# A change to a kernel

A Trainium2 kernel in raw Bass. Each change is traced through the code before it is run; then its result is given, and at the end why.

## The inputs

From the reference program:

~~~python
D_MODEL = 1024
BATCH = 1
SEQ = 512
DEPTH = 2
DN_HEADS = 4
DN_DK = 128
DN_DV = 128
DN_CONV = 4
DN_CHUNK = 64
DN_WIDTH = DN_HEADS * DN_DV
POOL_WINDOWS = (2, 4, 8, 16)
POOL_GROUP = 128
POOL_WIDTH = POOL_GROUP * len(POOL_WINDOWS)
SA_HEADS = 4
SA_HEAD_DIM = 128
SA_WIDTH = SA_HEADS * SA_HEAD_DIM
IDX_HEADS = 4
IDX_DIM = 64
TOPK_MAX = 256
Q_BLOCK = 128
ROPE_THETA = 10000.0
NORM_EPS = 1e-6
N_BRANCH = 3
BRANCH_WIDTH = 512
SPLIT_SIZES = (DN_WIDTH, DN_WIDTH, DN_WIDTH, DN_WIDTH, DN_HEADS, DN_HEADS,
               POOL_WIDTH, POOL_WIDTH,
               SA_WIDTH, SA_WIDTH, SA_WIDTH, SA_WIDTH, IDX_HEADS * IDX_DIM, IDX_DIM, IDX_HEADS,
               N_BRANCH * D_MODEL)
IN_WIDTH = sum(SPLIT_SIZES)
DEPTH_2 = 1
N_HEADS = 8
N_KV = 2
HEAD_DIM = 64
HPG = N_HEADS // N_KV
NSA_WIDTH = N_HEADS * HEAD_DIM
KV_WIDTH = N_KV * HEAD_DIM
ROPE_DIM = HEAD_DIM // 4
ROPE_THETA_2 = 500000.0
CMP_BLOCK = 32
CMP_STRIDE = 16
SLC_BLOCK = 64
N_SLC = 16
WINDOW = 512
def setup_inputs(seed=0):
    out = dict(first_inputs(seed))
    for name, value in second_inputs(seed + 1).items():
        if name != "x":
            out[name + "_2"] = value
    return out
def setup_inputs(seed=0):
    import zlib
    import numpy as np
    out = dict(_drawn_inputs(seed))
    spreads = {}
    factors = {'gate_b': 8.0,
     'dn_onorm': 5.524,
     'q_norm': 8.0,
     'k_norm': 8.0,
     'norm1_w_2': 8.0,
     'q_norm_w_2': 8.0,
     'k_norm_w_2': 21.816,
     'phi_k_pos_2': 64.0,
     'phi_v_pos_2': 194.68,
     'conv_b_2': 11.097,
     'lru_ba_2': 64.0,
     'lru_bx_2': 47.536,
     'norm2_w_2': 19.763}
    for name, (base, spread) in spreads.items():
        noise = np.random.default_rng([zlib.crc32(name.encode()), seed]).standard_normal(out[name].shape)
        drawn = base * np.exp(spread * noise) if base else spread * noise
        out[name] = jnp.asarray(drawn.astype(out[name].dtype))
    for name, factor in factors.items():
        out[name] = (out[name] * factor).astype(out[name].dtype)
    return out
~~~

## The kernel

This version passes the check below. Parts that the changes do not touch are left out, as marked.

~~~python
import math
from contextlib import ExitStack
import numpy as np
import concourse.bass as bass
from concourse import mybir
F32 = mybir.dt.float32
F32R = mybir.dt.float32r
ACT = mybir.ActivationFunctionType
ALU = mybir.AluOpType
AXX = mybir.AxisListType.X
T = 512
D = 1024
# ... lines 13 to 76 left out
def pack_units(I):
# ... lines 78 to 84 left out
    for n, key in enumerate(keys):
# ... lines 86 to 122 left out
        elif kind == "f2":
            _, q, d, a = key
# ... lines 125 to 130 left out
        self.at, self.parts, self.n = {}, [], 0
# ... lines 132 to 134 left out
        self.at[name] = (self.n, self.n + a.shape[1])
# ... lines 136 to 143 left out
def constants():
# ... lines 145 to 148 left out
    c.add("mean", np.full((128, 128), 1.0 / 128.0))
# ... lines 150 to 191 left out
def column_names():
    at, n = {}, 0
# ... lines 194 to 198 left out
    sizes += [("nrmA", 8), ("nrmB", 8), ("qn2", 1), ("kn2", 3), ("qswap2", 1), ("kswap2", 3), ("conv2", 32), ("convb", 8), ("ba", 8),
              ("bx", 8), ("lam", 8), ("posk", 16), ("posv", 16)]
    for name, k in sizes:
        at[name] = (n, n + k)
        n += k
    return at, n
def pack_columns(I):
    at, n = column_names()
# ... lines 207 to 230 left out
    put("conv2", I["conv_w_2"][0].reshape(4, 8, 128).transpose(2, 1, 0).reshape(128, 32))
# ... lines 232 to 236 left out
    put("posv", I["phi_v_pos_2"][0].reshape(16, 128).T)
    return c
class Nothing:
    def then_inc(self, sem, n=1):
# ... lines 241 to 260 stand in the diff
    "dve_sums": "acc acc2 f_sq f_t",
}
SEM_OF = {step: name for name, steps in SHARED.items() for step in steps.split()}
class Counts:
    def __init__(self, nc, stack):
        self.nc, self.stack, self.counting = nc, stack, True
# ... lines 267 to 279 left out
    def sig(self, name, *key, by=1):
        s = self.sem(name)
        if not name.startswith("free"):
            of = SEM_OF.get(name, name)
            self.n[of] = self.n.get(of, 0) + by
            if self.counting:
                assert (name, key) not in self.value, (name, key)
                self.value[(name, key)] = self.n[of]
        if self.counting:
            assert (name, key) not in self.used, (name, key)
            self.used.add((name, key))
        assert (name, key) in self.value, (name, key)
        return s, by
    def dma(self, name, *key):
        return self.sig(name, *key, by=16)
    def at(self, name, *key):
        return (None, 0) if self.counting else (self.sem(name), self.value[(name, key)])
# ... lines 297 to 304 left out
    def wait_ge(self, sem, value):
        if self.e is not None and self.passed.get(sem.name, 0) < value:
            self.passed[sem.name] = value
            self.e.wait_ge(sem, value)
    def dma(self, out, in_):
        return NOTHING if self.e is None else self.e.dma_start(out, in_)
class Vec(Lane):
    def tt(self, out, a, b, op):
        return NOTHING if self.e is None else self.e.tensor_tensor(out, a, b, op)
# ... lines 314 to 321 left out
    def cp(self, out, a):
        return NOTHING if self.e is None else self.e.tensor_copy(out, a)
# ... lines 324 to 331 left out
    def addred(self, out, a, b, scale, init, red, acc):
        return NOTHING if self.e is None else self.e.tensor_tensor_reduce(out, a, b, scale, init, ALU.add, red, acc)
# ... lines 334 to 337 left out
class Act(Lane):
    both = False
    def act(self, out, a, func, scale=1.0, bias=None, acc=None):
        if self.e is None:
            return NOTHING
        if func == ACT.Ln and not self.both:
            self.e.preload_act_table_set("natural_log_exp_and_others")
        if func in (ACT.Ln, ACT.Tanh):
            self.both = func == ACT.Ln
        kw = {}
        if bias is not None:
            kw["bias"] = bias
        if acc is not None:
            kw["accum_out"] = acc
        return self.e.activation(out, a, func, scale=scale, **kw)
    def cp(self, out, a):
        return NOTHING if self.e is None else self.e.activation(out, a, ACT.Copy)
# ... lines 355 to 359 left out
    def mm(self, out, lhsT, rhs, start, stop, share=False):
        return NOTHING if self.e is None else self.e.matmul(out, lhsT, rhs, start=start, stop=stop, skip_group_check=share)
# ... lines 362 to 367 left out
    for _ in main:
# ... lines 369 to 400 left out
    for _ in range(n):
# ... lines 402 to 409 left out
def build(nc, units, consts, tabA, tabB, cols, poolw, lruw, phi1, phi2, x_in, x_out, cpack, apack, bpack):
# ... lines 411 to 417 left out
    names, _ = column_names()
    ctx = ExitStack()
    bk = Counts(nc, ctx)
    sig, dma, at, nth = bk.sig, bk.dma, bk.at, bk.nth
# ... lines 422 to 486 left out
    def sb(name, shape, dt=F32, stack=ctx):
        return stack.enter_context(nc.sbuf_tensor(name, shape, dt))
    banks = [ctx.enter_context(nc.psum_tensor(f"bank{i}", [128, 512], F32)) for i in range(8)]
# ... lines 490 to 496 left out
    tmp = [sb(f"tmp{i}", [128, T]) for i in range(4)]
# ... lines 498 to 501 left out
    nacc, nr = sb("nacc", [128, T]), sb("nr", [128, T])
# ... lines 503 to 506 left out
    pad = [pads[:, i, :] for i in range(2)]
# ... lines 508 to 510 left out
    qk_d = nc.dram_tensor("qk", [128, 8, T], F32).ap()
# ... lines 512 to 517 left out
    layer = []
    for l in range(2):
        L = Tiles()
        layer.append(L)
        xstack.close()
        lay, dn, dtmp, p3, p4 = ExitStack(), ExitStack(), ExitStack(), ExitStack(), ExitStack()
        L.yA = sb(f"yA{l}", [128, 4, T], stack=lay)
        L.bias3 = sb(f"bias{l}", [128, 256 + 384 + 512], stack=lay)
        L.wi = sb(f"wi{l}", [128, 4, 4], stack=lay)
        L.qi, L.ki = sb(f"qi{l}", [128, 2, T], stack=dn), sb(f"ki{l}", [128, T], stack=dn)
        L.rw = sb(f"rw{l}", [128, T], stack=dn)
        L.tpc = sb(f"tpc{l}", [128, 2, 4, 4], stack=dn)
        L.gcol = sb(f"gcol{l}", [128, 2, 4, 4], stack=dn)
        L.egl = sb(f"egl{l}", [128, 4, 4], stack=dn)
        L.qf, L.kf, L.vf = [sb(f"{n}f{l}", [128, 4, T], stack=dn) for n in "qkv"]
        L.hb2 = sb(f"hb{l}", [128, 24], stack=dn)
        L.aT = sb(f"aT{l}", [128, 4, 4, 128], stack=dtmp)
        L.lT = sb(f"lT{l}", [128, 4, 4, 128], stack=dtmp)
        L.kd = L.lT
        L.ik, L.iks = [L.lT[:, c, :, :].rearrange("p a b -> p (a b)") for c in range(2)]
        L.X0 = sb(f"X0{l}", [128, 4, 4, 128], stack=dtmp)
        L.vn, L.Sx = L.X0[:, 0, :, :], [L.X0[:, 1 + i, :, :] for i in range(2)]
        L.XT0 = sb(f"XT0{l}", [128, 4, 4, 128], stack=dtmp)
        L.Y = [sb(f"Y{e}{l}", [128, T], stack=dtmp) for e in range(2)]
        L.ER = sb(f"ER{l}", [128, 4, T], stack=dtmp)
        L.E, L.R = [L.ER[:, e, :] for e in range(2)], [L.ER[:, 2 + e, :] for e in range(2)]
        kv = sb(f"kv{l}", [128, 4, T], stack=dtmp)
        L.kb, L.vb = [kv[:, e, :] for e in range(2)], [kv[:, 2 + e, :] for e in range(2)]
        L.M, L.inv = kv[:, 0:2, :].rearrange("p a (j i) -> p (a j) i", i=32), kv[:, 2:4, :]
        L.X, L.XT = L.inv[:, 0, :].rearrange("p (i c) -> p i c", c=16), L.inv[:, 1, :].rearrange("p (c i) -> p c i", i=32)
        L.aa4 = L.E + L.R
        L.aa4k = [L.aT[:, c, :, :].rearrange("p a b -> p (a b)") for c in range(4)]
        L.m8s = sb(f"m8s{l}", [128, 8], stack=dtmp)
        L.scs = sb(f"scs{l}", [128, T], stack=dtmp)
# ... lines 552 to 557 stand in the diff
        sb(f"dr_index{l}", [128, 3, T], stack=dr)
        L.rwr = sb(f"rwr{l}", [128, T], F32R, stack=dr)
# ... lines 560 to 565 stand in the diff
        lr.close()
        L.Lx = [sb(f"Lx{l}{i}", [128, T], stack=p3) for i in range(3)]
        L.qs, L.ks = [sb(f"{n}{l}", [128, 4, T], stack=p3) for n in ("qs", "ks")]
        sb(f"gapa{l}", [128, 80], stack=p3)
        L.acc = sb(f"acc{l}", [128, 8, T], stack=p3)
        L.cdg = sb(f"cdg{l}", [128, 128], stack=p3)
        L.pw = sb(f"pw{l}", [128, 4, 128], stack=p3)
        L.m8 = sb(f"m8{l}", [128, 16], stack=p3)
        L.st2 = sb(f"stat{l}", [128, 8], stack=p3)
        L.gt = [sb(f"gt{l}0", [128, T], stack=p3)]
        sb(f"gapy{l}", [128, 104], stack=p3)
        L.yh, L.yl = [sb(f"{n}{l}", [128, 4, T], F32R, stack=p3) for n in ("yh", "yl")]
        L.vs, L.zc = [sb(f"{n}{l}", [128, 4, T], stack=p3) for n in ("vs", "zc")]
        L.Px = sb(f"Px{l}", [128, 5 * 384], stack=p3)
# ... lines 580 to 582 left out
        L.mh, L.ml = [sb(f"{n}{l}", [128, 8, T], F32R, stack=p4) for n in ("mh", "ml")]
# ... lines 584 to 639 left out
    xcs, rr, ii, aa, gy = [lt[0], nacc], lt[1], lt[2], lt[3], nr
    kept_tiles = [kept4[:, i, :] for i in range(4)] + [nacc, nr, tmp[0], tmp[1]]
# ... lines 642 to 653 left out
    ident, ones, mean, blk, eps = C("ident"), C("ones"), C("mean"), C("blk"), C("eps")
# ... lines 655 to 672 left out
    def quad_done(b, *key):
        return done(*key, 3) if b == 3 else at("quad", *key, b)
    def pass_done(k, *key):
        return done(*key, k // 2) if k % 2 else at("pass", *key, k)
# ... lines 677 to 683 stand in the diff
        return 3 - j if j < 4 else 2 + j % 2
    def gelu_bank(c):
        return 1 + 6 * (c % 2)
    tile_of = {what: i for i, what in enumerate(rows_and_gates())}
    def gate_bank(j):
        return tile_of["gate", j] % 2 if j >= 4 else j
    def row_bank(c):
        return tile_of["row", c] % 2
# ... lines 692 to 697 left out
    def tensor_program(e):
# ... lines 699 to 706 left out
        def bank(b, *key):
            if held[b]:
                pe.wait_ge(*at(f"free{b}", *held[b]))
            held[b] = key
            bk.turn(f"free{b}", *key)
            return banks[b][:]
# ... lines 713 to 777 left out
        def norm(w, frees):
            def total():
                pe.wait_ge(*at("consts"))
                pe.wait_ge(*at("nacc", w, 7))
                pe.mm(bank(7, "norm", w), ones, nacc[:], True, True).then_inc(*sig("norm_mm", w))
# ... lines 783 to 787 left out
        def front1(l):
            for _ in tile(("small", l), 4, ("small", l), f"n{l}"):
                pass
            for c in range(12):
                for _ in tile(("p", l, 128 * c), 4 + (c + 1) % 4, ("conv", l, c), f"n{l}"):
                    pass
        def proj(l):
# ... lines 795 to 802 stand in the diff
                for kind, i in rows_and_gates():
                    if kind == "row":
                        yield tile(("p", l, 3080 + 128 * i), row_bank(i), ("qk", l, i), g), row(i)
                    else:
                        yield tile(gate_key(l, i), gate_bank(i), ("gate", l, i), g), idle(1)
            yield from lagged(jobs())
        def sums(b, x, name, *key):
            o = bank(b, name, *key)
            for c, q in enumerate(Q4):
                t = pe.mm(o[q, :], ones[:, 0:32], x[c][:], True, True)
            t.then_inc(*sig(f"{name}_mm", *key))
        def spread(mix, name, *key):
            pe.wait_ge(*at("spreadr"))
            pe.wait_ge(*at(f"{name}_mix", *key))
            for c, q in enumerate(Q4):
                t = pe.mm(bank(4 + c, f"{name}_row", *key, c), spreadr[q, 0:1].broadcast_to([32, 128]), mix[q, :], True, True)
            t.then_inc(*sig(f"{name}_up", *key))
# ... lines 820 to 827 left out
        def delta(l):
            L, aa4 = layer[l], layer[l].aa4
            yield
            pe.wait_ge(*at("dn_sq", l, 0, 3))
            sums(4, aa4, "dn", l, 0)
            pe.wait_ge(*at("dn_sq", l, 1, 3))
            sums(5, L.aa4k, "dn", l, 1)
            yield
            yield
            spread(L.mix[0], "dn", l, 0)
            yield
            spread(L.mix[1], "dn", l, 1)
            yield
            yield
            o = bank(4, "tp", l)
# ... lines 843 to 846 left out
            t.then_inc(*sig("tp", l))
            yield
            o = bank(5, "gl", l)
            pe.wait_ge(*at("free4", "tp", l))
            pe.mm(o[:, 0:16], ident[:, 127:128].broadcast_to([128, 128]), L.tpc[:, 0, :, :], True, True).then_inc(*sig("gl", l))
            yield
            for n in range(5):
                if n in (0, 2):
                    pe.wait_ge(*at("pick"))
                    pe.wait_ge(*at("g_mix", l))
                    for m in (n, n + 1):
                        pe.mm(bank(4 + m % 2, "G", l, m), spreadr[R1, 1 + m:2 + m].broadcast_to([8, 128]), L.gx[R1, :], True, True).then_inc(*sig("h_g", l, m))
                if n > 0:
# ... lines 860 to 864 left out
                    blocks(o7, kT, lambda i: kT[:, sq4(i)]).then_inc(*sig("h_kk", l, h))
                yield
            yield from idle(INVERSE)
            def head(h, e):
# ... lines 869 to 873 left out
                blocks(o, flat(L.lT), lambda i: L.X0[:, h, i, :]).then_inc(*sig("h_w", l, h))
# ... lines 875 to 880 left out
                t.then_inc(*sig("h_kv", l, h))
                yield
                for n in range(3):
# ... lines 884 to 890 left out
                    t.then_inc(*sig("h_r", l, h, n))
# ... lines 892 to 894 left out
                pe.wait_ge(*at("free7", "vt", l, h))
# ... lines 896 to 898 left out
                t.then_inc(*sig("h_uw", l, h))
# ... lines 900 to 902 left out
            for n in range(4):
                if n > 0:
                    o = bank(4, "vn", l, n)
                    pe.wait_ge(*at("free6", "w", l, 3))
                    pe.wait_ge(*at("free7", "S", l, n - 1))
                    for h in range(4):
                        t = pe.mm(o[:, sq4(h)], L.kf[:, h, sq4(n)], L.Sx[(n - 1) % 2][:, h, :], True, True)
                    t.then_inc(*sig("sc_w", l, n))
                yield
                pe.wait_ge(*(at("free4", "vn", l, n) if n > 0 else at("vn0", l)))
                if n < 3:
# ... lines 914 to 916 left out
                    t.then_inc(*sig("sc_s", l, n))
# ... lines 918 to 923 left out
                t.then_inc(*sig("sc_o", l, n))
                yield
        def select(l):
            L = layer[l]
            for b in range(1, 4):
                nk = 128 * (b + 1)
                yield from idle(SELECT[b - 1])
                for p in range(2):
                    pe.wait_ge(*at("ki", l))
                    pe.wait_ge(*at("qi", l, p))
                    for e in range(2):
                        r = slice(64 * e, 64 * e + 64)
                        t = pe.mm(bank(2 + e, "sel", l, b, 2 * p + e)[:, 0:nk], L.qi[r, p, sq4(b)], L.ki[r, 0:nk], True, True)
# ... lines 937 to 940 left out
        def front3(l):
            L, g = layer[l], f"n{l}"
            for j in range(4):
# ... lines 944 to 956 left out
                if j == 0:
                    pe.wait_ge(*at("on_sq", l, 3))
                    sums(4, L.aa4, "on", l)
                if j == 2:
                    spread_parts(L.mix, "on", l)
# ... lines 962 to 967 stand in the diff
                o = bank(2, "pm", l, i)
                pe.wait_ge(*at("free1", "pl", l, i))
                pe.wait_ge(*at("p3_in", l, "ks"))
                pe.mm(o, L.pw[:, i, :], tmp[(3 * i + 2) % 4][:], True, True).then_inc(*sig("pl_mm", l, i))
# ... lines 972 to 980 left out
        def merge(l, n):
            L = layer[l]
# ... lines 983 to 994 left out
        def sparse(l):
            L, u = layer[l], blocks4
            yield from idle(8)
            for n in range(len(u) + 4):
# ... lines 999 to 1010 left out
                    for i in range(b + 1):
                        t = pe.tr(o[:, sq4(i)], L.Lxr[(n - 2) % 3][:, sq4(i)], identr[:])
                    t.then_inc(*sig("sp_t", l, n - 2))
                if n < len(u):
# ... lines 1015 to 1021 stand in the diff
            g = f"m{w}"
            quad((key[0] + "q",) + key[1:], [("x", w, b) for b in range(4)], lambda k: at("hl", g, k), xh, xl)
            for m in range(4, 8):
                n = take(*key, m)
# ... lines 1026 to 1029 left out
        def proj2():
            def query(c):
                yield
                pe.wait_ge(*at("q2_sq", c))
                pe.mm(bank(4, "q2_mm", c), blk, tmp[c % 2][:], True, True).then_inc(*sig("q2_mm", c))
            def key(j):
                yield
                pe.wait_ge(*at("k2_sq", j))
                pe.mm(bank(5, "k2_mm", j), blk, tmp[2 + j][:], True, True).then_inc(*sig("k2_mm", j))
# ... lines 1039 to 1097 left out
        def lru():
            def gates(c):
# ... lines 1100 to 1103 left out
                pe.mm(o3, lw[c % 2][:, 1, :], xcs[c % 2][:], True, True).then_inc(*sig("lru_mm", c))
# ... lines 1105 to 1147 left out
        def nsa():
            yield from idle(2)
            pe.wait_ge(*at("kcr"))
            pe.wait_ge(*at("q2r", 3))
# ... lines 1152 to 1195 left out
            for n in range(len(u) + 3):
# ... lines 1197 to 1202 left out
                if n < len(u):
                    b, j, c, w = u[n]
                    nk = 128 * (b + 1)
                    pe.wait_ge(*at("k2r", 1))
# ... lines 1207 to 1259 left out
        for _ in proj2():
# ... lines 1261 to 1267 left out
    def scalar_program(e):
        ac = Act(e)
# ... lines 1270 to 1286 left out
        def rnorm(out, src, b, ln_key, name, *key, scale=1.0):
            ac.act(out, src, ACT.Ln, scale, eps).then_inc(*sig(f"free{b}", *ln_key))
            ac.wait_ge(*at(f"free{b}", *ln_key))
            ac.act(out, out, ACT.Exp, -0.5).then_inc(*sig(name, *key))
        def raw_high(w, k):
            ac.act(raw[w][0][:, k, :], xts[w][:, k, :], ACT.Identity, K(norm_of[w], k), 0.0).then_inc(*sig("xh", w, k))
        def square(w, k):
            x = xts[w][:, k, :]
            if k == 0:
                ac.act(norm_sum(w)[:], x, ACT.Square, D ** -0.5).then_inc(*sig("sq", w, 0))
            else:
                if k > 4:
                    ac.wait_ge(*at("nacc", w, k - 4))
                ac.act(tmp[k % 4][:], x, ACT.Square, D ** -0.5).then_inc(*sig("sq", w, k))
        def norm(w):
            key, g = quads[w], feeds[w]
            rooted, split_k = False, 0
            for j in range(5):
# ... lines 1305 to 1308 left out
                if not rooted and 2 * j >= turn_of[w]:
                    ac.wait_ge(*at("norm_mm", w))
                    ac.act(nr[:], banks[7][:], ACT.Ln, 1.0, eps).then_inc(*sig("free7", "norm", w))
                    ac.wait_ge(*at("free7", "norm", w))
                    ac.act(banks[7][:], nr[:], ACT.Exp, -0.5).then_inc(*sig("nrb", w))
                    ac.act(nr[:], nr[:], ACT.Exp, -0.5).then_inc(*sig("nr", w))
# ... lines 1315 to 1324 left out
        def gate(l, j):
            n, m, g, b = (1, 0, 2)[j // 8], j % 8, gate_at(j), gate_bank(j)
            bias = layer[l].hb2[:, 8 * n + m:8 * n + m + 1]
# ... lines 1328 to 1332 left out
        def front1(l):
            L = layer[l]
# ... lines 1335 to 1338 left out
            for c in range(12):
# ... lines 1340 to 1345 left out
                else:
                    ac.wait_ge(*at("conv_v", l, c - 2, 4))
                ac.act(cv[:], banks[b][:], ACT.Identity, K(f"conv{l}", 4 * c + 3), 0.0).then_inc(*sig("conv_0", l, c))
# ... lines 1349 to 1355 left out
                ac.act(th[:], cv[:], ACT.Tanh, 0.5).then_inc(*sig("conv_th", l, c))
                if c >= 4:
                    f, h = c // 4 - 1, c % 4
                    ac.wait_ge(*at("conv_v", l, c - 4, 4))
                    ac.act((L.aa4, L.aa4k)[f][h][:], (L.qf, L.kf)[f][:, h, :], ACT.Square, 0.5).then_inc(*sig("dn_sq", l, f, h))
        def proj(l):
            def index_q(c):
                x = row_tiles(c)[0]
                if c == 0:
                    ac.wait_ge(*at("conv_v", l, 11, 4))
                ac.wait_ge(*done("p", l, 5128 + 128 * c))
# ... lines 1367 to 1373 stand in the diff
                else:
# ... lines 1375 to 1384 stand in the diff
                ac.wait_ge(*(at("conv_v", l, 11, 4) if j < 6 else at(f"spill{gate_at(j)}", "gate", l, j - 2)))
                gate(l, j)
                yield
            def jobs():
# ... lines 1389 to 1396 left out
        def delta(l):
            L, aa4 = layer[l], layer[l].aa4
            ac.wait_ge(*at("hb2", l))
            yield
            for f in range(2):
                ac.wait_ge(*at("dn_mm", l, f))
                rnorm(aa4[f][:], banks[4 + f][:], 4 + f, ("dn", l, f), "dn_r", l, f)
# ... lines 1404 to 1414 left out
            ac.wait_ge(*at("gl", l))
            ac.act(L.egl[:].rearrange("p b c -> p (b c)"), banks[5][:, 0:16], ACT.Exp).then_inc(*sig("egl", l))
            ac.wait_ge(*at("free5", "gl", l))
# ... lines 1418 to 1420 left out
            for n in range(5):
                if n < 4:
                    e = n % 2
                    ac.wait_ge(*at("h_g", l, n))
# ... lines 1425 to 1444 left out
            def head(h, e):
                s = 4 + e
                ac.wait_ge(*at("h_w", l, h))
# ... lines 1448 to 1451 left out
                ac.wait_ge(*at("h_kv", l, h))
                ac.act(L.vb[e], banks[7][:], ACT.Copy, 0.5).then_inc(*sig("free7", "vt", l, h))
# ... lines 1454 to 1457 left out
                ac.wait_ge(*at("h_uw", l, h))
# ... lines 1459 to 1463 left out
            for n in range(4):
                yield
                ac.wait_ge(*at("sc_o", l, n))
                ac.cp(L.yA[:, :, sq4(n)], f4(banks[5 + n % 2][:])).then_inc(*sig(f"free{5 + n % 2}", "yA", l, n))
                ac.wait_ge(*at(f"free{5 + n % 2}", "yA", l, n))
                ac.act(L.ER[:, :, sq4(n)], L.yA[:, :, sq4(n)], ACT.Square).then_inc(*sig("on_sq", l, n))
# ... lines 1470 to 1483 left out
        def pair(l, n, c, src):
            ac.cp(layer[l].yh[:, c, :], src).then_inc(*sig("yh", l, n, c))
        def front3(l):
            L = layer[l]
            for j in range(4):
                take("v", l, j)
                if j == 1:
                    ac.wait_ge(*at("on_mm", l))
# ... lines 1492 to 1499 left out
            for c in range(4):
                yield from tile(("p", l, 4616 + 128 * c))
                ac.wait_ge(*done("p", l, 4616 + 128 * c))
                ac.wait_ge(*(at(f"spill{c}", "qk", l, 6 + c) if c < 2 else at(f"spill{c}", "gate", l, 20 + c)))
# ... lines 1504 to 1513 left out
            def pooled(g):
                ac.wait_ge(*done("p", l, 2056 + 128 * g))
                u = tmp[(3 * g + 2) % 4]
                if g > 0:
                    ac.wait_ge(*at("pl_mm", l, g - 1))
                ac.cp(u[:], banks[1][:]).then_inc(*sig("free1", "pl", l, g))
                yield
                ac.wait_ge(*(at("free2", "pm", l, g - 1) if g > 0 else at("qk_o", l, 7)))
                ac.wait_ge(*at("pl_mm", l, g))
                ac.cp(pad[0][:, 16:16 + T], banks[2][:]).then_inc(*sig("pl_p", l, g))
# ... lines 1524 to 1526 left out
            def gated(c):
                b = c % 2
                ac.wait_ge(*done("p", l, 1536 + 128 * c))
                ac.wait_ge(*((at("yl", l, 1, 3) if c == 0 else at("pl_mm", l, 3)) if c < 2 else at("yAg", l, c - 2)))
# ... lines 1531 to 1543 left out
        def merge(l, n):
            for mp in range(4):
                take("br", l, n, mp)
                for j in range(2):
# ... lines 1548 to 1552 left out
                    if n == 0 and (mp, j) == (3, 1):
                        for c in range(3):
                            ac.wait_ge(*read(l, 0, c))
                            ac.wait_ge(*at("free7", "C", l, c))
# ... lines 1557 to 1587 left out
        def headnorm(x, a, width, sq, mm, b, r):
            ac.act(a[:, 0:width], x, ACT.Square, 0.125).then_inc(*sig(*sq))
# ... lines 1590 to 1736 left out
        def nsa():
# ... lines 1738 to 1742 left out
            for n in range(len(u) + 3):
# ... lines 1744 to 1747 left out
                if n - 3 in ends2 and ends2[n - 3][1] == 1:
                    b = ends2[n - 3][0]
                    ac.wait_ge(*at("ns_o", b, 1))
                    ac.cp(onT[:, :, sq4(b)], f4(banks[7][:])).then_inc(*sig("free7", "yo", b))
# ... lines 1752 to 1771 left out
            for c in range(4):
                ac.wait_ge(*done("lup", 7))
                ac.wait_ge(*at("free7", "yo", 3))
# ... lines 1775 to 1783 left out
        def ffn():
            for n, part, jobs, at_edge in slots():
# ... lines 1786 to 1808 left out
                if part is not None and part[0] == 3:
                    _, d, i = part
# ... lines 1811 to 1840 left out
        for l in range(2):
# ... lines 1842 to 1846 left out
            ac.wait_ge(*at("free7", "C", l, 3))
            pair(l, 2, 3, layer[l].zc[:, 3, :])
            for _ in merge(l, 2):
# ... lines 1850 to 1858 left out
        for _ in proj2():
# ... lines 1860 to 1866 left out
    def vector_program(e):
        dv = Vec(e)
# ... lines 1869 to 1871 left out
        def square(w, k):
            if k > 0:
                dv.wait_ge(*at("sq", w, k))
                if k > 1:
                    dv.wait_ge(*at("nacc", w, k - 1))
                a = norm_sum(w)
                dv.tt(nacc[:] if k == 7 else a[:], a[:], tmp[k % 4][:], ALU.add).then_inc(*sig("nacc", w, k))
# ... lines 1879 to 1881 left out
        def norm(w):
# ... lines 1883 to 1892 left out
            dv.wait_ge(*at("nr", w))
# ... lines 1894 to 1896 left out
        def rope(out, src, rotated, s1, cos, sin, free, name, *key):
            dv.tt(s1, rotated, sin, ALU.mult).then_inc(*sig(*free))
            dv.tt(out, src, cos, ALU.mult).then_inc(*sig("rope", name, *key))
            dv.wait_ge(*at(*free))
            dv.wait_ge(*at("rope", name, *key))
            dv.tt(out, out, s1, ALU.add).then_inc(*sig(name, *key))
        def index(out, x, xs, swapped, name, *key):
            dv.wait_ge(*swapped)
            dv.tt(out, x[:], TA("cosI"), ALU.mult).then_inc(*sig("rope", name, *key, 0))
            dv.tt(xs, xs, TA("sinI"), ALU.mult).then_inc(*sig("rope", name, *key, 1))
            dv.wait_ge(*at("rope", name, *key, 1))
            dv.tt(out, out, xs, ALU.add).then_inc(*sig(name, *key))
        def front1(l):
            L = layer[l]
            a, b = names[f"gateb{l}"]
            dv.ts(L.hb2[:], col[:, a:b], 0.5, ALU.mult).then_inc(*sig("hb2", l))
            for j in range(4):
                dv.wait_ge(*low(f"n{l}", 7 - j))
                dv.wait_ge(*quad_done(j, "gq", l))
                dv.tt(tmp[3 - j][:], banks[j][:], nr[:], ALU.mult).then_inc(*sig(f"free{j}", "gate", l, j))
            dv.set(L.rw[:], 0.0).then_inc(*sig("rw0", l))
            def small(c):
# ... lines 1919 to 1925 left out
                if c == 5:
                    dv.wait_ge(*at("tab", "A"))
                    index(L.ki[:], L.ik, L.iks, at("swapik", l, 4), "ki", l)
            for c in range(12):
                b = 4 + (c + 1) % 4
                cv, th = conv_tiles(c)
                dv.wait_ge(*at("conv_0", l, c))
                for i in range(1, 4):
                    if i > 1:
                        dv.wait_ge(*at("conv_v", l, c, i - 1))
                    t = dv.stt(cv[:, i:T], banks[b][:, 0:T - i], K(f"conv{l}", 4 * c + 3 - i), cv[:, i:T], ALU.mult, ALU.add)
                    t.then_inc(*(sig("conv_v", l, c, i) if i < 3 else sig(f"free{b}", "conv", l, c)))
                small(c)
                dv.wait_ge(*at("conv_th", l, c))
                dv.stt((L.qf, L.kf, L.vf)[c // 4][:, c % 4, :], th[:], 1.0, cv[:], ALU.add, ALU.mult).then_inc(*sig("conv_v", l, c, 4))
        def proj(l):
            L = layer[l]
            dv.wait_ge(*at("hb", ("in", 0)[l], 7))
            if l == 1:
# ... lines 1945 to 1956 stand in the diff
                dv.wait_ge(*at("qk_sq", l, c))
                dv.stt(x[:], x[:], K(f"{w}n{l}"), TA("cosA"), ALU.mult, ALU.mult).then_inc(*sig("qk_n", l, c, 0))
# ... lines 1959 to 1968 stand in the diff
                for kind, i in rows_and_gates():
                    yield idle(1), row(i) if kind == "row" else idle(1)
            yield from lagged(jobs())
        def mixed(mix, x, name, *key):
            dv.wait_ge(*at(f"{name}_hi", *key))
            dv.stt(mix[:], mix[:].bitcast(F32), C("later"), x[:], ALU.mult, ALU.subtract).then_inc(*sig(f"{name}_mix", *key))
        def delta(l):
            L, aa4 = layer[l], layer[l].aa4
            yield
            for m in range(2):
                mixed(L.mix[m], aa4[m], "dn", l, m)
            for f in range(2):
# ... lines 1981 to 1983 left out
                dv.wait_ge(*at("dn_up", l, f))
# ... lines 1985 to 1987 left out
                if f == 0:
# ... lines 1989 to 1998 left out
                    dv.cp(L.gx[R1, :], L.rw[R1, :]).then_inc(*sig("g_hi", l))
                    dv.wait_ge(*at("g_hi", l))
                    dv.stt(L.gx[R1, :], L.gx[R1, :].bitcast(F32), C("second")[R1, :], L.rw[R1, :], ALU.mult, ALU.subtract).then_inc(*sig("g_mix", l))
# ... lines 2002 to 2005 left out
            dv.wait_ge(*at("tp", l))
            dv.cp(gc, bv[:, :, 32:36])
            dv.cp(beta, bv[:, :, 0:4])
            dv.cp(L.wi[:], bv[:, :, 68:72]).then_inc(*sig("free4", "tp", l))
            yield
            dv.wait_ge(*at("egl", l))
            dv.wait_ge(*at("free4", "tp", l))
            dv.tt(L.gcol[:, 1, :, :], f4(banks[5][:, 0:16]), gc, ALU.subtract).then_inc(*sig("free5", "gl", l))
# ... lines 2014 to 2016 left out
            for n in range(5):
                if n < 4:
                    s, E = 4 + n % 2, f4(L.E[n % 2][:])
                    dv.wait_ge(*at("h_eg", l, n))
                    if n > 1:
                        dv.wait_ge(*at("free7", "l", l, n - 2))
# ... lines 2023 to 2025 left out
                if n > 0:
# ... lines 2027 to 2030 left out
                    dv.wait_ge(*at("h_kk", l, h))
# ... lines 2032 to 2041 left out
            dv.wait_ge(*at("free7", "l", l, 3))
# ... lines 2043 to 2059 left out
            def head(h, e):
# ... lines 2061 to 2064 left out
                dv.wait_ge(*at("h_kv", l, h))
                dv.wait_ge(*at("gcol", l))
                if h > 1:
                    dv.wait_ge(*at("h_uw", l, h - 2))
# ... lines 2069 to 2071 left out
                for n in range(3):
                    dv.wait_ge(*at("h_r", l, h, n))
# ... lines 2074 to 2082 left out
            for n in range(4):
# ... lines 2084 to 2087 left out
                else:
                    dv.wait_ge(*at("sc_w", l, n))
                    dv.tt(L.vn, u4[:, :, n, :], f4(banks[4][:]), ALU.subtract).then_inc(*sig("free4", "vn", l, n))
                yield
                if n == 0:
                    dv.wait_ge(*at("sc_s", l, n))
                    dv.cp(L.Sx[0], f4(banks[7][:])).then_inc(*sig("free7", "S", l, n))
                elif n < 3:
                    S = L.Sx[n % 2]
                    dv.wait_ge(*at("sc_o", l, n - 1))
                    dv.wait_ge(*at("free7", "S", l, n - 1))
                    dv.tt(S, L.Sx[(n - 1) % 2], L.egl[:, n, :].unsqueeze(2).broadcast_to([128, 4, 128]), ALU.mult).then_inc(*sig("sc_e", l, n))
                    dv.wait_ge(*at("sc_s", l, n))
                    dv.wait_ge(*at("sc_e", l, n))
                    dv.tt(S, S, f4(banks[7][:]), ALU.add).then_inc(*sig("free7", "S", l, n))
                yield
        def select(l):
            L = layer[l]
            m8, sc = L.m8s[:], L.scs
            for b in range(1, 4):
# ... lines 2108 to 2110 left out
                for h in range(4):
                    o = banks[2 + h % 2][:, 0:nk]
                    dv.wait_ge(*at("sel_r", l, b, h))
                    if h == 0:
                        dv.wait_ge(*at("free4", "tp", l))
# ... lines 2116 to 2139 left out
        def front3(l):
            L = layer[l]
            yield from idle(3)
            dv.wait_ge(*at("on_up", l))
            dv.wait_ge(*at("hn", l))
            for c in range(4):
                dv.stt(L.yA[:, c, :], L.yA[:, c, :], colx[:, 1:2], banks[4 + c][:], ALU.mult, ALU.mult).then_inc(*sig(f"free{4 + c}", "on_row", l, c))
            yield
            for c in range(4):
                yield
# ... lines 2150 to 2155 stand in the diff
                twice_silu(tmp[3 * g % 4][:], tmp[(3 * g + 1) % 4], 0, "pg", l, g)
                yield
            def pooled(g):
                z = tmp[3 * g % 4]
                m8 = L.m8[:]
                if g == 0:
                    dv.wait_ge(*at("qk_o", l, 7))
                    dv.set(pad[0][:, 0:16], 0.0)
                    dv.set(pad[1][:, 0:16], 0.0).then_inc(*sig("pl_v", l, "zero"))
                    dv.wait_ge(*at("pl_v", l, "zero"))
                yield
                dv.wait_ge(*at("pl_p", l, g))
                a, b = pad
# ... lines 2169 to 2189 left out
            def gated(c):
                z, th, b = tmp[2 * c % 4], tmp[(2 * c + 1) % 4], c % 2
                dv.wait_ge(*at("ga_a", l, c))
# ... lines 2193 to 2205 left out
        def split(l, n, c, src):
            L = layer[l]
            dv.wait_ge(*at("yh", l, n, c))
            dv.tt(L.yl[:, c, :], src, L.yh[:, c, :].bitcast(F32), ALU.subtract).then_inc(*sig("yl", l, n, c))
        def merge(l, n):
            L = layer[l]
# ... lines 2212 to 2232 left out
        def sparse(l):
            L, u = layer[l], blocks4
            yield from idle(8)
            for n in range(len(u) + 4):
                if n >= 7 and n % 4 == 3:
                    h = u[n - 4][0]
                    dv.wait_ge(*at("sp_o", l, h))
                    dv.stt(L.zc[:, h, :], L.zc[:, h, :], 0.5, banks[7][:], ALU.mult, ALU.mult).then_inc(*sig("free7", "C", l, h))
                if n < len(u):
# ... lines 2242 to 2246 left out
                    dv.wait_ge(*(at("p3_in", l, "ks") if b == 0 else at("sel", l, b)))
# ... lines 2248 to 2267 left out
        def proj2():
            dv.wait_ge(*at("tab", "B"))
            for c in range(4):
                dv.wait_ge(*quad_done(c, "q2q"))
                dv.tt(lt[c][:], banks[c][:], nr[:], ALU.mult).then_inc(*sig(f"free{c}", "q2", c))
# ... lines 2273 to 2334 left out
        def lru():
            def recurrence(c):
                xc, g2, b = xcs[c % 2], tmp[(2 * c + 1) % 4], gelu_bank(c)
                dv.wait_ge(*at("gelu_a", c, 2))
                if c > 0:
                    dv.wait_ge(*at("rec_v", c - 1, 5))
                dv.stt(gy[:], g2[:], 1.0, banks[b][:], ALU.add, ALU.mult).then_inc(*sig(f"free{b}", "g1", c))
                dv.wait_ge(*at("free3", "ii", c))
                dv.stt(ii[:], ii[:], 1.0, xc[:], ALU.add, ALU.mult).then_inc(*sig("rec_v", c, 0))
                yield
                dv.wait_ge(*at("rec_a", c, 2))
                dv.stt(rr[:], xc[:], 1.0, rr[:], ALU.add, ALU.mult).then_inc(*sig("rec_v", c, 1))
                dv.wait_ge(*at("rec_v", c, 1))
                dv.ts(rr[:], rr[:], 1e-18, ALU.max).then_inc(*sig("rec_v", c, 2))
                yield
                dv.wait_ge(*at("rec_a", c, 4))
                dv.stt(ii[:], ii[:], 0.5, rr[:], ALU.mult, ALU.mult).then_inc(*sig("rec_v", c, 3))
                dv.wait_ge(*at("rec_v", c, 3))
                dv.scan(xc[:], aa[:], ii[:], 0.0).then_inc(*sig("rec_v", c, 4))
                dv.wait_ge(*at("rec_v", c, 4))
                dv.stt(xc[:], xc[:], 0.5, gy[:], ALU.mult, ALU.mult).then_inc(*sig("rec_v", c, 5))
                yield
            prev = iter(())
            for c in range(8):
# ... lines 2359 to 2361 left out
                dv.wait_ge(*at("conv2_0", c))
                for i in range(1, 4):
                    if i > 1:
                        dv.wait_ge(*at("conv2", c, i - 1))
                    t = dv.stt(xc[:, i:T], banks[0][:, 0:T - i], K("conv2", 4 * c + 3 - i), xc[:, i:T], ALU.mult, ALU.add)
                    t.then_inc(*(sig("conv2", c, i) if i < 3 else sig("free0", "xc", c)))
# ... lines 2368 to 2389 left out
        def nsa():
# ... lines 2391 to 2419 left out
            for n in range(len(u) + 3):
                if n < len(u):
                    b, j, c, w = u[n]
                    nk, i = 128 * (b + 1), 64 + 8 * (n % 3)
                    sums = stc[:, i + 4:i + 4 + 2 * w].rearrange("p (g k) -> p g k", g=2)
# ... lines 2425 to 2472 left out
        def weight_sum(n):
            if n >= n_units or keys[n][0] != "f2" or keys[n][3] not in (1, 2, 4, 5):
                return
            _, q, d, i = keys[n]
# ... lines 2477 to 2502 left out
        def hidden(q, t):
            k, r, s = t // 2, tmp[t % 4], f_scratch(q, t // 2)
            b = hidden_bank(q, t)
            if q == 0 and t < 4:
                dv.wait_ge(*low("nB", 4 + t))
                dv.wait_ge(*quad_done(t, "f1q"))
                dv.stt(r[:], banks[t][:], 0.0, nr[:], ALU.max, ALU.mult).then_inc(*sig(f"free{t}", "f1", 0, t))
# ... lines 2510 to 2549 left out
        dv.set(pad[1][:], 0.0).then_inc(*sig("warm"))
        dv.wait_ge(*at("warm"))
        dv.ts(spreadr[:, 0:1], pad[1][:, 0:1], -1.0 / 16.0, ALU.add).then_inc(*sig("spreadr"))
# ... lines 2553 to 2593 left out
        for _ in proj2():
# ... lines 2595 to 2601 left out
    def pool_program(e):
# ... lines 2603 to 2616 left out
        def take(count=1):
            for _ in range(count):
# ... lines 2619 to 2636 left out
        def delta(l):
            L = layer[l]
# ... lines 2639 to 2642 left out
            for n in range(5):
                if n > 0:
                    h = n - 1
                    gp.wait_ge(*at("h_eg", l, h))
                    gp.wait_ge(*at("h_kk", l, h))
                    gp.tt(L.qf[:, h, :], L.qf[:, h, :], L.Y[h % 2][:], ALU.mult).then_inc(*sig("h_qg", l, h))
                yield
        def lru():
            def parts(c):
                xc = xcs[c % 2]
                gp.wait_ge(*at("rec_v", c, 5))
# ... lines 2654 to 2674 left out
        for l in range(2):
            norm(("in", 0)[l])
            take(13)
            def jobs():
                for _ in range(30):
# ... lines 2680 to 2682 left out
            L = layer[l]
# ... lines 2684 to 2692 left out
    def sync_program(e):
        sp = Lane(e)
# ... lines 2695 to 2703 left out
        def take(count=1):
            for _ in range(count):
# ... lines 2706 to 2709 left out
            yield
        def proj(l):
            def swap(out, x, n, name, *key):
                for a in range(0, 128, 2 * n):
# ... lines 2714 to 2725 stand in the diff
                sp.wait_ge(*at("qk_o", l, c))
                sp.dma(qk_d[:, c, :], row_tiles(c)[0][:]).then_inc(*dma(f"spill{c % 2}", "qk", l, c))
            def gate(j):
                sp.wait_ge(*at(f"free{gate_bank(j)}", "gate", l, j))
# ... lines 2730 to 2737 left out
        def delta(l):
            L = layer[l]
            yield from idle(10)
            for f in range(2):
                yield
                sp.wait_ge(*at("free7", "l", l, 2 * f + 1))
# ... lines 2744 to 2764 left out
        def gates(l, i):
            if i < 24:
# ... lines 2767 to 2769 left out
                sp.dma(layer[l].gt[i % 3][:], gates_d[order[i]]).then_inc(*dma(f"gt{i % 3}", l, i))
# ... lines 2771 to 2815 left out
        def lru():
            for c in range(8):
# ... lines 2818 to 2822 left out
                if c + 2 < 8:
                    sp.wait_ge(*at("lru_mm", c))
# ... lines 2825 to 2843 left out
        for l in range(2):
            L = layer[l]
# ... lines 2846 to 2862 left out
            sp.wait_ge(*at("free7", "on_row", l, 3))
            sp.wait_ge(*at("sel", l, 3))
            for g in range(2):
                sp.wait_ge(*at(f"spill{g}", "qk", l, 6 + g))
                sp.wait_ge(*at(f"spill{2 + g}", "gate", l, 22 + g))
            sp.dma(L.pw[:], poolw[l]).then_inc(*dma("p3_in", l, "pw"))
            sp.dma(L.cdg[:], cd_d[:, 384:512]).then_inc(*dma("p3_in", l, "cdg"))
            sp.dma(L.qs[:], qk_d[:, 0:4, :]).then_inc(*dma("p3_in", l, "qs"))
            sp.dma(L.ks[:], qk_d[:, 4:8, :]).then_inc(*dma("p3_in", l, "ks"))
            for i in range(3):
                gates(l, i)
            take(4 + 12)
            for n in range(3):
                for mp in range(4):
                    take()
# ... lines 2878 to 2885 left out
            sp.wait_ge(*at("free7", "x", l, 7))
# ... lines 2887 to 2890 left out
        for _ in proj2():
# ... lines 2892 to 2905 left out
    with nc.Block() as block:
        @block.sync
        def _(e):
            sync_program(e)
        @block.tensor
        def _(e):
            tensor_program(e)
        @block.vector
        def _(e):
            vector_program(e)
        @block.scalar
        def _(e):
            scalar_program(e)
        @block.gpsimd
        def _(e):
# ... lines 2921 to 2946 left out
~~~

## The check

Each version is built for the chip and then run in the instruction-level simulator with its race detector on. The run must end, and the outputs must be finite and agree with the reference within bounds. A version can fail by a data race, a semaphore race, a deadlock, NaN or inf, wrong values, a read of memory that it has not written, or a refusal by the build. The simulator fills memory that was never written with NaN and refuses most reads of bytes that still belong to an earlier tile.

## Change 1, to the kernel above

~~~diff
--- before.py
+++ after.py
@@ -241,20 +241,20 @@
         return self
 NOTHING = Nothing()
 SHARED = {
-    "pe_heads": "dn_mm tp gl h_g h_kk dn_up on_up h_w h_kv h_r h_uw sc_w sc_s sc_o on_mm",
-    "pe_rows": "norm_mm qk_mean q2_mm k2_mm pl_mm lru_mm",
+    "pe_heads": "dn_mm tp gl h_g h_kk dn_up on_up qk_up h_w h_kv h_r h_uw sc_w sc_s sc_o on_mm",
+    "pe_rows": "norm_mm qk_mm q2_mm k2_mm pl_mm lru_mm",
     "pe_attend": "sel_mm sp_s sp_t sp_o ns_s ns_t ns_o cm_s cm_t",
     "pe_compress": "ph_mm c_tr c_out ck_mm",
     "pe_tiles": "vtok vtok2 br nup",
     "act_small": "small_a lam_a",
     "act_heads": "dn_hi on_hi dn_sq dn_r on_sq on_r egl gexp h_eg h_dt h_vb h_xt",
-    "act_rows": "pl_p qk_sq qk_r q2_sq q2_r k2_sq k2_r conv_0 conv2_0 conv_th zc_a pl_a ga_a gelu_a rec_a",
+    "act_rows": "pl_p qk_sq qk_r qk_hi q2_sq q2_r k2_sq k2_r conv_0 conv2_0 conv_th zc_a pl_a ga_a gelu_a rec_a",
     "act_attend": "sel_r sp_e ns_e cm_e gs_a",
     "act_compress": "cg_a ck_sq ck_r",
     "pool_zero": "vcz0 sC0",
     "dve_small": "spreadr colx identr pick rw0 hb2 small_v hn gcol lam kz0 gs",
     "dve_heads": "dn_mix g_hi g_mix h_e h_n h_k vn0 sc_e inv",
-    "dve_rows": "qi ki qk_n qk_o q2_n q2r k2_n k2r rope conv_v conv2 gelu rec_v",
+    "dve_rows": "qi ki qk_n qk_o qk_mix q2_n q2r k2_n k2r rope conv_v conv2 gelu rec_v",
     "dve_attend": "top sel sp_r sp_n ns_r ns_n cm_v cm_n",
     "dve_pool": "pl_v pl_m pl_u pl_z yAg",
     "dve_compress": "cz cg ck_n kcr",
@@ -552,6 +552,7 @@
         L.cdiag = sb(f"cdiag{l}", [128, 128], stack=dtmp)
         L.mix = [sb(f"mix{f}{l}", [128, T], F32R, stack=dtmp) for f in range(2)]
         L.gx = sb(f"gx{l}", [128, T], F32R, stack=dtmp)
+        L.rmix = [L.gx, sb(f"rmix{l}", [128, T], F32R, stack=dtmp)]
         dtmp.close()
         dn.close()
         dr = ExitStack()
@@ -560,6 +561,8 @@
         sb(f"dr_small{l}", [128, 80], stack=dr)
         sb(f"dr_q{l}", [128, 4, T], stack=dr)
         L.kfr, L.vfr = [sb(f"{n}fr{l}", [128, 4, T], F32R, stack=dr) for n in "kv"]
+        sb(f"dr_heads{l}", [128, 24 + 14 * 1024 + 8 + 640], stack=dr)
+        L.sq = [nacc, nr] + [sb(f"rsq{i}{l}", [128, T], stack=dr) for i in range(2)]
         dr.close()
         lr = ExitStack()
         L.Lxr = [sb(f"Lxr{l}{i}", [128, T], F32R, stack=lr) for i in range(3)]
@@ -677,7 +680,7 @@
     def norm_sum(w):
         return banks[5] if w == "in" else nacc
     def row_tiles(c):
-        return tmp[c % 2], pad[c % 2][:, 16:16 + T], (nacc, nr)[c % 2]
+        return tmp[c % 2], pad[c % 2][:, 16:16 + T]
     def conv_tiles(c):
         return tmp[2 - 2 * (c % 2)], tmp[3 - 2 * (c % 2)]
     def gate_at(j):
@@ -795,8 +798,9 @@
             g = f"n{l}"
             def row(c):
                 yield
-                pe.wait_ge(*at("qk_sq", l, c))
-                pe.mm(bank(3, "qk_mean", l, c), mean, row_tiles(c)[2][:], True, True).then_inc(*sig("qk_mean", l, c))
+                if c % 4 == 3:
+                    pe.wait_ge(*at("qk_sq", l, c))
+                    sums(3, layer[l].sq, "qk", l, c // 4)
             def jobs():
                 for c in range(2):
                     yield tile(("p", l, 5128 + 128 * c), c, ("iq", l, c), g), idle(1)
@@ -962,6 +966,8 @@
                 yield
             for c in range(4):
                 yield from tile(("p", l, 4616 + 128 * c), c, ("zc", l, c), g)
+                if c % 2 == 1:
+                    spread(L.rmix[c // 2], "qk", l, c // 2)
                 yield
             def pooled(i):
                 yield
@@ -1015,7 +1021,7 @@
                     h, b = u[n]
                     nk = 128 * (b + 1)
                     o = bank(4 + n % 3, "sp_s", l, n)
-                    pe.wait_ge(*at("p3_in", l, "ks"))
+                    pe.wait_ge(*at("free7", "qk_row", l, 1, 3))
                     pe.mm(o[:, 0:nk], L.qs[:, h, sq4(b)], L.ks[:, h, 0:nk], True, True).then_inc(*sig("sp_s", l, n))
                 yield
         def out(key, w, xh, xl):
@@ -1367,7 +1373,7 @@
                 ac.cp(x[:], banks[c][:]).then_inc(*sig(f"free{c}", "iq", l, c))
                 yield
             def row(c):
-                b, (x, _, x2) = row_bank(c), row_tiles(c)
+                L, b, f, x = layer[l], row_bank(c), c // 4, row_tiles(c)[0]
                 ac.wait_ge(*done("p", l, 3080 + 128 * c))
                 if c < 2:
                     ac.wait_ge(*at("qi", l, c))
@@ -1375,10 +1381,19 @@
                     ac.wait_ge(*at(f"spill{c % 2}", "qk", l, c - 2))
                 ac.cp(x[:], banks[b][:]).then_inc(*sig(f"free{b}", "qk", l, c))
                 ac.wait_ge(*at(f"free{b}", "qk", l, c))
-                ac.act(x2[:], x[:], ACT.Square).then_inc(*sig("qk_sq", l, c))
-                yield
-                ac.wait_ge(*at("qk_mean", l, c))
-                rnorm(x2[:], banks[3][:], 3, ("qk_mean", l, c), "qk_r", l, c)
+                if c == 2:
+                    ac.wait_ge(*at("dn_up", l, 1))
+                if c == 4:
+                    ac.wait_ge(*at("qk_mix", l, 0))
+                ac.act(L.sq[c % 4][:], x[:], ACT.Square).then_inc(*sig("qk_sq", l, c))
+                yield
+                if c % 4 == 3:
+                    ac.wait_ge(*at("qk_mm", l, f))
+                    rnorm(nacc[:], banks[3][:], 3, ("qk", l, f), "qk_r", l, f, scale=1.0 / 128.0)
+                    ac.wait_ge(*at("qk_r", l, f))
+                    if f == 0:
+                        ac.wait_ge(*at("h_g", l, 3))
+                    ac.cp(L.rmix[f][:], nacc[:]).then_inc(*sig("qk_hi", l, f))
                 yield
             def gate_of(j):
                 ac.wait_ge(*done(*gate_key(l, j)))
@@ -1945,12 +1960,12 @@
                 dv.wait_ge(*at("kept_x", 0))
             dv.wait_ge(*at("tab", "A"))
             def index_q(c):
-                x, xs, _ = row_tiles(c)
+                x, xs = row_tiles(c)
                 yield
                 yield
                 index(L.qi[:, c, :], x, xs, at(f"swap{c}", "iq", l, 96), "qi", l, c)
             def row(c):
-                x, xs, x2 = row_tiles(c)
+                x, xs = row_tiles(c)
                 w = "q" if c < 4 else "k"
                 yield
                 dv.wait_ge(*at(f"swap{c % 2}", "qk", l, c, 64))
@@ -1959,10 +1974,10 @@
                 dv.stt(xs, xs, K(f"{w}swap{l}"), TA("sinA"), ALU.mult, ALU.mult).then_inc(*sig("qk_n", l, c, 1))
                 yield
                 dv.wait_ge(*at("qk_n", l, c, 1))
-                dv.tt(x[:], x[:], xs, ALU.add).then_inc(*sig("qk_n", l, c, 2))
-                dv.wait_ge(*at("qk_n", l, c, 2))
-                dv.wait_ge(*at("qk_r", l, c))
-                dv.tt(x[:], x[:], x2[:], ALU.mult).then_inc(*sig("qk_o", l, c))
+                dv.tt(x[:], x[:], xs, ALU.add).then_inc(*sig("qk_o", l, c))
+                if c % 4 == 3:
+                    yield
+                    mixed(layer[l].rmix[c // 4], nacc, "qk", l, c // 4)
             def jobs():
                 for c in range(2):
                     yield idle(1), index_q(c)
@@ -2150,6 +2165,13 @@
                 dv.wait_ge(*at("zc_a", l, c))
                 dv.wait_ge(*at("free7", "on_row", l, 3))
                 twice_silu(L.zc[:, c, :], tmp[c], c, "zc", l, c)
+                if c >= 2:
+                    f = c - 2
+                    dv.wait_ge(*at("qk_up", l, f))
+                    dv.wait_ge(*at("p3_in", l, ("qs", "ks")[f]))
+                    for h in range(4):
+                        x = (L.qs, L.ks)[f][:, h, :]
+                        dv.tt(x, x, banks[4 + h][:], ALU.mult).then_inc(*sig(f"free{4 + h}", "qk_row", l, f, h))
                 yield
             def gate_of(g):
                 dv.wait_ge(*at("pl_a", l, g))
@@ -2714,12 +2736,12 @@
                     sp.dma(out[a:a + n, :], x[a + n:a + 2 * n, :]).then_inc(*dma(name, *key, a))
                     sp.dma(out[a + n:a + 2 * n, :], x[a:a + n, :]).then_inc(*dma(name, *key, a + n))
             def index_q(c):
-                x, xs, _ = row_tiles(c)
+                x, xs = row_tiles(c)
                 sp.wait_ge(*at(f"free{c}", "iq", l, c))
                 swap(xs, x, 32, f"swap{c}", "iq", l)
                 yield
             def row(c):
-                x, xs, _ = row_tiles(c)
+                x, xs = row_tiles(c)
                 sp.wait_ge(*at(f"free{row_bank(c)}", "qk", l, c))
                 swap(xs, x, 64, f"swap{c % 2}", "qk", l, c)
                 yield from idle(7)
~~~

### Trace

Step 1, inventory.
- SHARED: `qk_up` joins pe_heads, `qk_mm` replaces `qk_mean` in pe_rows, `qk_hi` joins act_rows, `qk_mix` joins dve_rows.
- dtmp stack: `L.rmix = [L.gx, rmix{l}]`, one new 512-float tile after gx.
- dr stack: a gap `dr_heads`, then `rsq0`, `rsq1`. `L.sq = [nacc, nr, rsq0, rsq1]`.
- `row_tiles` returns two items instead of three.
- Tensor `row`: one `sums(3, ...)` per four rows.
- Tensor front3: `spread(L.rmix[c // 2], "qk", l, c // 2)` at c = 1 and 3, banks 4 to 7.
- Tensor sparse: `sp_s` waits on free7 ("qk_row", l, 1, 3).
- Scalar `row`: squares into `L.sq[c % 4]`, waits at c = 2 and 4, rnorm and the qk_hi copy at c = 3 and 7.
- Vector `row`: the multiply by r is removed, `mixed` is added at c = 3 and 7.
- Vector front3: qs and ks multiplied by banks 4 to 7.
- Sync: two-item unpacking.

Step 2, arithmetic. The old form multiplied each rotated row by rsqrt(mean + eps). `sums` now puts each head's partition sum in a 32-partition quadrant of bank 3, and Ln with scale 1/128 and eps, then Exp with -0.5, gives the same factor. The multiply moves to qs/ks after the reload. The factor is per token, so delaying it past the weights and cos/sin is algebraically the same.

Step 3, bank 3 bookkeeping. `bank(3, "qk", l, f)` takes the key ("qk", l, f), and rnorm signals `free3` with that key. The copies of x signal `free{b}` with ("qk", l, c), where row_bank is 0 or 1. Those are different names, so no key repeats.

Step 4, layout, in floats from the base of dn. qi and ki 1536, rw 512, tpc+gcol+egl 80, qf/kf/vf 6144: 8272. The dr stack mirrors it: dr_index 1536, rwr 512, dr_small 80, dr_q 2048, kfr+vfr 4096: 8272. No tile is hidden between `L.aT` and `L.scs`; the line numbers are continuous there.

Step 5, what follows 8272 in dn/dtmp. hb2 24; aT, lT, X0, XT0 at 2048 each, 8192; Y 1024; ER 2048; kv 2048: 13312 in all. Then m8s 8, scs 512, cdiag 128. That gives 24 + 13312 + 8 + 640 = 13984, where mix0 starts. mix0 and mix1 take 1024, so gx starts at 15008, and the new rmix tile at 15520.

Step 6, where rsq lands. The gap is `24 + 14 * 1024 + 8 + 640` = 24 + 14336 + 648 = 15008. So rsq0 has exactly gx's bytes, which are rmix[0], and rsq1 has exactly those of rmix[1]. The scalar wait at c = 2 is `at("dn_up", l, 1)`, which frees mix0 and mix1; neither is what rsq0 covers. Does the overlap matter?

Step 7, first group. At c = 2 ScalarE writes `L.sq[2]` = gx bytes. Vector delta fills gx (`g_hi`, `g_mix`), and `h_g` 0 to 3 read it on TensorE. The wait covers only dn_up 1; the wait on h_g 3 stands at c = 3, after this write. Whether an ACT wait in delta has already passed h_g 3 depends on `rows_and_gates()` and on the interleaving, which are left out. The sync row does `idle(7)` before its spill and row 2 waits for spill 0, so row 2 comes only after that spill, perhaps late enough. A race here is possible but not established.

Step 8, second group. c = 3: sums 0 is done (`qk_mm`), rnorm writes nacc, `qk_hi` writes rmix[0], and `mixed(rmix[0], nacc)` finishes it as qk_mix 0. c = 4 waits for qk_mix 0 before overwriting nacc. c = 5 writes nr. c = 6 runs `ac.act(L.sq[2][:], x[:], ACT.Square)`, which writes rsq0 = rmix[0]. The finished q factors are replaced by squares of key row 2. This is ordered after qk_mix 0 by the wait at c = 4, and it happens on every schedule.

Step 9, is rmix[0] rebuilt before use? The only writes under that name are qk_hi 0 and mixed 0, both before c = 6. The reader is `spread(L.rmix[0], "qk", l, 0)` in front3, at c = 1. TensorE has by then waited for qk_sq 7 in its own stream (sums for c = 7), so the read follows the overwrite. No detector has a cause to report this pair.

Step 10, the value read. `spreadr` column 0 is -1/16, summed over 32 partitions. For a proper mix it restores the factor; for raw squares it yields minus two times a mean of squares. Every q head is scaled by a finite, negative number unrelated to its norm, and the softmax logits of sparse attention change sign and size. The bytes were written, so they are neither NaN nor unwritten.

Step 11, rmix[1]. sq[3] is written at c = 3 and c = 7. TensorE reads it for sums 1, and ScalarE waits for `qk_mm` 1 before `qk_hi` writes rmix[1]. Only `mixed` writes it between that and the spread. The k factors survive.

Step 12, nacc and nr. Their old use as x2 is gone. c = 4 overwrites nacc after qk_mix 0. c = 5 overwrites nr after qk_mm 0, which the same queue waited on at c = 3.

Step 13, front3. p3 as printed sums to 21200 floats, below 23280 if its base equals dn's; the remaining allocations are left out. Vector waits for `qk_up` and `p3_in`, and the multiply takes one PSUM input and one SBUF input, which is legal. `sp_s` waits for the last k multiply, at the end of a strict FIFO queue, and q's multiplies come earlier.

Step 14, weighing. The certain fault is the overwrite of rmix[0] by the square of row 6, through a gap 1024 floats too long; it gives finite wrong q in both layers. The gx race at row 2 would be reported instead if row 2 runs before h_g 3, which the printed lines do not settle. The forecast is finite wrong values, with a data race as the alternative.

Verdict before the run: it gives wrong values (chance of passing: 4 in 100).

### Result

The version read memory that it had not written, or went out of bounds.

~~~text
RuntimeError: Attempt to read data for sbuf tensor gx0 (id: 59) accessed memory that's potentially conflicting with
  - rsq00 (line 488, 
~~~

## Trying a fix

Steps 6 and 8 found the fault: the 15008-float gap puts `rsq00` on `gx0`, alias of `rmix[0]`, so a later `gx0` read is refused. The cut message names neither reader nor engine. With 13 * 1024, `rsq0`/`rsq1` cover `mix0`/`mix1`, which `dn_up` 1 frees.

~~~diff
--- before.py
+++ after.py
@@ -562,5 +562,5 @@
         sb(f"dr_q{l}", [128, 4, T], stack=dr)
         L.kfr, L.vfr = [sb(f"{n}fr{l}", [128, 4, T], F32R, stack=dr) for n in "kv"]
-        sb(f"dr_heads{l}", [128, 24 + 14 * 1024 + 8 + 640], stack=dr)
+        sb(f"dr_heads{l}", [128, 24 + 13 * 1024 + 8 + 640], stack=dr)
         L.sq = [nacc, nr] + [sb(f"rsq{i}{l}", [128, T], stack=dr) for i in range(2)]
         dr.close()
~~~

The gap becomes 13984 floats, where `mix0` starts, so both square tiles leave `gx` and `rmix`. The wait for `dn_up` 1 covers the last delta reads of both mixes, and the output norm refills them only in front3, after `qk_mm` 1. The stack gets shorter. What remains is the order of row 3 against `h_g` 3 in the left-out interleaving, where a deadlock could hide; that seems unlikely. Chance of passing: 85 in 100.

The patched version failed with a semaphore race.

~~~text
SemaphoreRace: DVE (I-12211) waits for semaphore $191 s_p3_in >= 48, which can be met by SP (I-305) (incremented it to 16), SP (I-306) (incremented it to 32), SP (I-307) (incremented it to 48) and also by SP (I-306) (incremented it to 32), SP (I-307) (incremented it to 48), SP (I-308) (incremented it to 64): on hardware the wait may pass after either.
~~~

### A second try, on top of the first

The first fault is gone: the `gx0` refusal no longer shows, and another fault, which it hid, does. The four loads `pw`, `cdg`, `qs` and `ks` each add 16 to `s_p3_in`, with no wait between them. DVE's `p3_in` wait for `qs`, added in front3, asks for 48. The message's SP I-305 to I-307 fit the first three loads and I-308 the last; I-306 to I-308 also supply 48 while I-305 is outstanding. In general, any 48 of the 64 increments can meet the wait, so `qs` itself may be incomplete. Nothing orders the `ks` increments after the wait or after the counted ones. The repair asks for the full count: key `ks`, as the printed `pm` and sparse waits already do. The `ks` choice for f = 1 was right.

~~~diff
--- before.py
+++ after.py
@@ -2169,5 +2169,5 @@
                     f = c - 2
                     dv.wait_ge(*at("qk_up", l, f))
-                    dv.wait_ge(*at("p3_in", l, ("qs", "ks")[f]))
+                    dv.wait_ge(*at("p3_in", l, "ks"))
                     for h in range(4):
                         x = (L.qs, L.ks)[f][:, h, :]
~~~

The wait now asks for 64 in the first layer and 128 in the second, the totals of whole groups, so no partial set of loads meets it. SP issues `ks` directly after `qs` with no wait between, so no new cycle arises. The other printed `p3_in` waits already use `ks`. A further hidden fault in the moved multiply or in left-out waits is the remaining risk, but the printed order looks sound. Chance of passing: 85 in 100.

The patched version passed the check.

The pass confirms both repairs together; the first alone had failed, the second was not run alone, and nothing was run on a chip. The patch cures both faults and keeps the change. It gives up one overlap: the q multiply now also waits for the `ks` load. A separate semaphore for `qs` would avoid that. That the output norm refills the mixes "only in front3", that `dn_up` 1 covers their last delta reads, and that the count is 128 in the second layer rest on left-out lines.

## Why change 1 failed

The check's description gives the first rule: most reads of bytes that still belong to an earlier tile are refused. Before the change the squares went to `nacc` and `nr`, which shared nothing with `gx`. The second rule, for DMAs that share a semaphore, is that an uncounted increment must come after the wait or after the counted ones. Before the change every printed `p3_in` wait asked for `ks`. By the code, a chip could scale q by squares or multiply it before it lands (not run).

The trace in hindsight. Steps 5 to 9 found the overlap and the certain overwrite. Steps 9, 10 and 14 then chose the wrong failure. "No detector has a cause to report this pair" and "The bytes were written, so they are neither NaN nor unwritten" assumed that only races and unwritten bytes are caught. The check also refuses most reads of bytes held by another tile, and `rsq0` and `gx` are separate `sb(...)` tiles. That settled a refused read as the forecast before the run.

Step 13 passed over a second fault, which the run after the first patch showed. It took "Vector waits for `qk_up` and `p3_in`" as enough without asking which DMA of the group the wait names. Engine increments of a later DMA can fill the count of an earlier one, as the page "DMA: Bandwidth & Descriptors" of the Trainium skill says of two DMAs in flight on one semaphore.

To carry over. When a gap is sized so that new tiles reuse bytes of a closed stack, add up both stacks and list each old tile that is read after the new write without first being written again under its own name; in the check most such reads are refused, not merely a wrong value. When a new wait names a DMA that is not the last on a shared semaphore, check that the increments of the later ones are ordered after the wait or after the increments that it counts.
